# A change to a kernel

A Trainium2 kernel in Tile. Each change is traced through the code before it is run; then its result is given, and at the end why.

## The inputs

From the reference program:

~~~python
D_MODEL = 1024
BATCH = 1
SEQ = 2048
DEPTH = 2
GRID_W = 64
CTX_LEN = 256
N_EVEN = (DEPTH + 1) // 2
N_ODD = DEPTH // 2
NORM_EPS = 1e-6
SSD_WIDTH = D_MODEL
SSD_HEAD_DIM = 64
SSD_HEADS = SSD_WIDTH // SSD_HEAD_DIM
SSD_GROUPS = 4
SSD_STATE = 128
SSD_CONV = 5
SSD_CHUNK = 128
CONV_CH = SSD_WIDTH + 2 * SSD_GROUPS * SSD_STATE
S5_WIDTH = D_MODEL // 2
S5_GROUP = 16
S5_GROUPS = S5_WIDTH // S5_GROUP
S5_STATE = 64
DT_MIN = 1e-3
DT_MAX = 1e-1
EVEN_CUTS = [SSD_WIDTH, SSD_WIDTH + CONV_CH, SSD_WIDTH + CONV_CH + 2 * SSD_HEADS,
             SSD_WIDTH + CONV_CH + 2 * SSD_HEADS + S5_WIDTH]
EVEN_IN = EVEN_CUTS[-1] + S5_WIDTH
EVEN_OUT = SSD_WIDTH + S5_WIDTH
ATTN_HEAD_DIM = 64
ATTN_Q_HEADS = D_MODEL // ATTN_HEAD_DIM
ATTN_KV_HEADS = 4
ATTN_Q_BLOCK = 128
Q_W = ATTN_Q_HEADS * ATTN_HEAD_DIM
KV_W = ATTN_KV_HEADS * ATTN_HEAD_DIM
ODD_CUTS = [Q_W, Q_W + KV_W, Q_W + 2 * KV_W]
ODD_IN = 2 * Q_W + 2 * KV_W
ROPE_PAIRS = ATTN_HEAD_DIM // 4
ROPE_THETA = 10000.0
~~~

The reference program's inputs, by name, type and shape:

~~~text
x: float32 [1, 2048, 1024]
c: float32 [1, 1024]
ctx: float32 [1, 256, 1024]
c_ctx: float32 [1024]
ada_w: float32 [2, 1024, 3072]
ada_b: float32 [2, 3072]
ev_w_in: float32 [1, 1024, 4128]
ev_conv_w: float32 [1, 2048, 5]
ev_conv_b: float32 [1, 2048]
ev_dt_bias: float32 [1, 2, 16]
ev_a_log: float32 [1, 2, 16]
ev_d_ssd: float32 [1, 16]
ev_ssd_norm: float32 [1, 1024]
ev_lam_re: float32 [1, 2, 32, 64]
ev_lam_im: float32 [1, 2, 32, 64]
ev_log_step: float32 [1, 2, 32]
ev_b_re: float32 [1, 32, 64, 16]
ev_b_im: float32 [1, 32, 64, 16]
ev_c_re: float32 [1, 2, 32, 16, 64]
ev_c_im: float32 [1, 2, 32, 16, 64]
ev_d_s5: float32 [1, 512]
ev_glu_w: float32 [1, 512, 512]
ev_glu_b: float32 [1, 512]
ev_w_out: float32 [1, 1536, 1024]
od_w_in: float32 [1, 1024, 2560]
od_q_gain: float32 [1, 64]
od_k_gain: float32 [1, 64]
od_w_out: float32 [1, 1024, 1024]
final_gain: float32 [1024]
~~~

## The kernel

This version passes the check below. Parts that the changes do not touch are left out, as marked.

~~~python
import math
from contextlib import ExitStack
import concourse.bass as bass
import concourse.tile as tile
from concourse import mybir
from concourse._compat import with_exitstack
from concourse.masks import make_identity
F32 = mybir.dt.float32
F32R = mybir.dt.float32r
F16 = mybir.dt.float16
BF16 = mybir.dt.bfloat16
AF = mybir.ActivationFunctionType
# ... lines 13 to 25 left out
        self.ctx, self.tc, self.nc, self.I, self.S = ctx, tc, tc.nc, I, S
# ... lines 27 to 46 left out
def modulation(E, parts, width, pool, wps, bufs=2, psbufs=1, ahead=None, bank=None):
    nc, I, S = E.nc, E.I, E.S
# ... lines 49 to 92 left out
    nc, I, S, tc = E.nc, E.I, E.S, E.tc
# ... lines 94 to 275 left out
    nc, I, S = E.nc, E.I, E.S
# ... lines 277 to 403 left out
def ssd(E, keep, slots):
    nc, I, S, tc = E.nc, E.I, E.S, E.tc
# ... lines 406 to 408 left out
    with ExitStack() as outer:
# ... lines 410 to 677 left out
        with ExitStack() as ctx:
# ... lines 679 to 686 left out
            NH = 2 * NCH
# ... lines 688 to 768 left out
            for h in range(NH + 1):
                c, j = divmod(h, 2)
                live = h < NH
# ... lines 772 to 785 left out
                if live and j == 0 and c + 1 < NCH:
# ... lines 787 to 808 left out
                if live:
# ... lines 810 to 872 left out
    nc, I, S, tc = E.nc, E.I, E.S, E.tc
# ... lines 874 to 948 left out
    nc, I, S, tc = E.nc, E.I, E.S, E.tc
# ... lines 950 to 1242 left out
    nc, I, S, tc = E.nc, E.I, E.S, E.tc
# ... lines 1244 to 1635 left out
def odd_attention(E, out):
    nc, I, S, tc = E.nc, E.I, E.S, E.tc
    v, gp = nc.vector, nc.gpsimd
    with ExitStack() as ctx:
        kp = ctx.enter_context(tc.tile_pool(name="at_k", bufs=2, side="right", reuse_waits="tile"))
        sp = ctx.enter_context(tc.tile_pool(name="at_l", bufs=2, reuse_waits="tile"))
# ... lines 1642 to 1677 left out
                gp.tensor_tensor(out=vv[:, :, 65:129], in0=x, in1=vv[:, :, 0:64], op=ALU.subtract)
            else:
                v.scalar_tensor_tensor(out=vv[:, :, 65:129], in0=x, scalar=E.vscale[:, 0:1], in1=vv[:, :, 0:64],
                                       op0=ALU.mult, op1=ALU.subtract)
        OW = {}
        def out_weights(u, b):
            n = u - 1
            k, half = divmod(n, 2)
            if b == 0 and half == 1 and 0 <= k + 1 < KC:
                OW[k + 1] = sp.tile([P, DM], F32, tag=("oh", "ol")[k % 2], name="wr", bufs=1)
                nc.sync.dma_start(out=OW[k + 1], in_=I["od_wo"][:, k + 1])
            if b == 0 and n == 0:
                for w in ("wh", "wl"):
                    W[w] = (wp if w == "wh" else vp).tile([P, KC, DM], F32R, tag=w, name=w)
            if b == 2 and 0 < n <= 2 * KC:
                kk, h = divmod(n - 1, 2)
                cs = slice(h * 512, h * 512 + 512)
                split_raw(nc, v, W["wh"][:, kk, cs], W["wl"][:, kk, cs], OW[kk][:, cs])
            if b == 2 and 0 <= n < 2 * KC:
                cs = slice(half * 512, half * 512 + 512)
                gp.tensor_tensor(out=OW[k][:, cs], in0=OW[k][:, cs], in1=gate[:, cs], op=ALU.mult)
        QT = [None] * 16
        UN = {}
        todo, small = {}, []
        def unit(u):
            return u // 16, (u // 4) % 4, u % 4
        def s_step(u, b):
            qt, kv, hh = unit(u)
            if b == 0:
                if hh == 0 and u // 4 + 1 < 64:
                    load_q(u // 4 + 1)
                UN[u] = dict(mx=kp.tile([P, 8], F32, tag="mx", name="mx", bufs=4), st=[None] * NTH)
            U, Q = UN[u], QB[u // 4]
            st = U["st"][b] = pp.tile([P, TH], F32, tag=f"st{b}", name="st", bufs=2)
            mx = U["mx"]
            ps = sps.tile([P, 1024], F32, tag="s", name="s", bufs=2)
            for c0, n in ((0, 512), (512, TH - 512)):
                for i in range(2):
                    nc.tensor.matmul(ps[:, c0:c0 + n], Q[:, hh % 2, i, hh // 2], KS[kv][:, b * TH + c0:b * TH + c0 + n],
                                     start=(i == 0), stop=(i == 1))
            v.tensor_tensor_reduce(out=st, in0=ps[:, :TH], in1=zero.to_broadcast([P, TH]), scale=1.0,
                                   scalar=NEG if b == 0 else mx[:, b - 1:b], op0=ALU.add, op1=ALU.max,
                                   accum_out=mx[:, b:b + 1])
            if b == NTH - 1:
                v.tensor_scalar(out=mx[:, 6:7], in0=mx[:, b:b + 1], scalar1=-1.0, scalar2=LOGP, op0=ALU.mult, op1=ALU.add)
        def exp_step(u, b):
            st = UN[u]["st"][b]
            nc.scalar.activation(out=st, in_=st, func=AF.Exp, bias=UN[u]["mx"][:, 6:7])
        def n_step(u, b):
            n = DCH[b] * P
            nat = UN[u]["nat", b] = pp.tile([P, 2, n], F16, tag=f"nat{b}", name="nat", bufs=2)
            p = UN[u]["st"][b][:, :n]
            gp.tensor_scalar(out=nat[:, 0], in0=p, scalar1=1.0, scalar2=0.0, op0=ALU.mult, op1=ALU.add)
            gp.tensor_tensor(out=nat[:, 1], in0=p, in1=nat[:, 0], op=ALU.subtract)
        def d_step(u, b):
            T = UN[u]["T", b] = pp.tile([P, 2 * DCH[b], P], F16, tag=f"T{b}", name="T", bufs=2)
            nc.sync.dma_start_transpose(out=T, in_=UN[u]["nat", b].rearrange("p a c -> p (a c)"))
        def t_step(u):
            pt = UN[u]["pt"] = tps.tile([P, TCH, P], F32, tag="tp", name="tp")
            for j, c in enumerate(range(DCH[0] + DCH[1], NS)):
                b, k = divmod(c, TH // P)
                nc.tensor.transpose(pt[:, j], UN[u]["st"][b][:, k * P:(k + 1) * P], E.ident)
        def split_step(u):
            hi, lo = [pp.tile([P, TCH, P], F16, tag=n, name=n, bufs=2) for n in ("hi", "lo")]
            pt = UN[u]["pt"]
            nc.scalar.activation(out=hi, in_=pt, func=AF.Copy)
            UN[u]["hl"] = hi, lo
        def lower_step(u):
            hi, lo = UN[u]["hl"]
            v.tensor_tensor(out=lo, in0=UN[u]["pt"], in1=hi, op=ALU.subtract)
        def pv_step(u, g):
            qt, kv, hh = unit(u)
            if g == 0:
                UN[u]["pv"] = sps.tile([P, 130], F32, tag="pv", name="pv", bufs=1)
            pv = UN[u]["pv"]
            c0, n = ((0, DCH[0]), (DCH[0], DCH[1]), (DCH[0] + DCH[1], TCH))[g]
            for k in range(n):
                c = c0 + k
                if g < 2:
                    hi, lo = [UN[u]["T", g][:, i * n + k, :] for i in range(2)]
# ... lines 1758 to 1764 stand in the diff
                    else:
                        nc.tensor.matmul(pv[:, 0:65], lo, V2[:, c, kv, 0:65], start=False, stop=False)
        def pv_end(u):
            qt, kv, hh = unit(u)
            pv = UN[u]["pv"]
            if u % 16 == 3:
                QT[qt] = sp.tile([P, DM], F32, tag="o", name="o", bufs=1)
            if u % 16 == 0:
                SG[qt] = sp.tile([P, DM], F32, tag="sg", name="sg", bufs=1)
                nc.sync.dma_start(out=SG[qt], in_=S["sg"][qt * P:(qt + 1) * P, :])
            if hh == 0:
                QR[kv % 2] = sp.tile([P, 4, 130], F32, tag="r", name="r")
            R = QR[kv % 2]
            nc.scalar.activation(out=R[:, hh, 0:129], in_=pv[:, 0:129], func=AF.Copy)
            if hh == 3:
                oc = QT[qt][:, kv * 256:(kv + 1) * 256].rearrange("p (h d) -> p h d", d=HD)
                rs = sp.tile([P, 4, 1], F32, tag="rs", name="rs")
                v.reciprocal(rs, R[:, :, 64:65])
                of = QT[qt][:, kv * 256:(kv + 1) * 256]
                sgk = SG[qt][:, kv * 256:(kv + 1) * 256]
                small.extend([
                    lambda: gp.tensor_tensor(out=oc, in0=R[:, :, 0:64], in1=R[:, :, 65:129], op=ALU.add),
                    lambda: gp.tensor_tensor(out=oc, in0=oc, in1=rs.to_broadcast([P, 4, HD]), op=ALU.mult),
                    lambda: gp.tensor_tensor(out=of, in0=of, in1=sgk, op=ALU.mult)])
            del UN[u]
            if u % 16 == 15:
                finish(qt, u + 1)
        def finish(qt, w):
            qc = slice(qt * P, (qt + 1) * P)
            o = QT[qt]
            F = {}
            def tr(q):
                if q == 0:
                    F["oh"] = sp.tile([P, KC, P], F32R, tag="oh", name="oh", bufs=1)
                    F["ol"] = sp.tile([P, KC, P], F32R, tag="ol", name="ol", bufs=1)
                pt = sps.tile([P, 512], F32, tag="po", name="pt", bufs=1)
                for k in range(4):
                    kk = 4 * q + k
                    nc.tensor.transpose(pt[:, k * P:(k + 1) * P], o[:, kk * P:(kk + 1) * P], E.ident)
                ks = slice(4 * q, 4 * q + 4)
                p4 = pt.rearrange("p (k t) -> p k t", t=P)
                nc.scalar.activation(out=F["oh"][:, ks], in_=p4, func=AF.Copy)
                sub_lo(v, F["ol"][:, ks], p4, F["oh"][:, ks])
            def mm(c, k):
                cs = slice(c * 512, (c + 1) * 512)
                if c == 0 and k == KC // 2:
                    F["h"] = sp.tile([P, DM], F32, tag="h", name="h", bufs=1)
                    nc.sync.dma_start(out=F["h"], in_=S["h"][NCTX + qt * P:NCTX + (qt + 1) * P, :])
                if k == 0:
                    F["po"] = sps.tile([P, 512], F32, tag="po", name="po", bufs=1)
                po, oh, ol = F["po"], F["oh"], F["ol"]
                wh, wl = W["wh"][:, k, cs], W["wl"][:, k, cs]
                nc.tensor.matmul(po, oh[:, k], wh, start=(k == 0), stop=False)
                nc.tensor.matmul(po, oh[:, k], wl, start=False, stop=False)
                nc.tensor.matmul(po, ol[:, k], wh, start=False, stop=(k == KC - 1))
                if k == KC - 1:
                    v.tensor_tensor(out=F["h"][:, cs], in0=po, in1=F["h"][:, cs], op=ALU.add)
            def norm():
                F["r"] = rms_rstd(E, sp, F["h"].rearrange("p (k c) -> p k c", c=P), DM, "fr", F["oh"])
            def end(c):
                h, cs = F["h"], slice(c * 512, (c + 1) * 512)
                nc.scalar.activation(out=h[:, cs], in_=h[:, cs], func=AF.Copy, scale=F["r"])
                v.tensor_tensor(out=h[:, cs], in0=h[:, cs], in1=fg[:, cs], op=ALU.mult)
# ... lines 1828 to 1834 stand in the diff
        NU = 256
        load_keys(0)
        load_values()
        todo[-1, 0] = [lambda: load_keys(1)]
        todo[-1, 1] = [lambda: nc.sync.dma_start(out=gate, in_=S["gate"][1, 0:1].broadcast_to([P, DM]))]
        todo[0, 2] = [lambda: gp.tensor_scalar(out=gate, in0=gate, scalar1=E.vscale[:, 1:2], scalar2=0.0,
                                               op0=ALU.mult, op1=ALU.add)]
        todo[1, 1] = [lambda: load_keys(2)]
        todo[2, 1] = [lambda: nc.sync.dma_start(out=fg, in_=I["final_gain"].broadcast_to([P, DM]))]
        todo[4, 1] = [lambda: load_keys(3)]
        for i in range(-2 * NTH, (NU + 2) * NTH):
            u, b = divmod(i, NTH)
            if 0 <= i + VSTEP < NS // 3:
                values(i + VSTEP)
            out_weights(u, b)
            live = lambda w: 0 <= w < NU
            if live(u + 2):
# ... lines 1852 to 1868 stand in the diff
                lower_step(u)
            if small:
                small.pop(0)()
            for f in todo.pop((u, b), []):
                f()
        for k in sorted(todo):
            for f in todo[k]:
                f()
SCRATCH = {
    "aT": (KC, P, T), "uT": (512, T), "un": (T, 512), "xn": (T, 1024), "bn": (T, 512),
    "bT": (512, T), "cT": (512, T), "dtT": (32, T),
    "gate": (2, 2, DM), "acs": (2, NCH, 16, P), "y": (T, 1024), "sb": (NCH, P, 1024), "s5o": (512, T),
    "ssdr": (P, 4, 2 * NCH * 16), "E": (NG, 16, ESZ), "s5r": (P, sum(w for _, w in S5R)), "y5": (T, 512), "h": (T, 1024),
    "q": (16, NKV, P, 2, 2, P), "kh": (256, T), "kl": (256, T), "v": (T, 256), "sg": (2048, 1024),
}
@with_exitstack
def tile_hybrid(ctx, tc, I, out, phases=None, preload=None, dumps=None):
    nc = tc.nc
    on = lambda p: phases is None or p in phases
    dpool = ctx.enter_context(tc.tile_pool(name="scratch", bufs=1, space=DRAM, reuse_waits="tile"))
    S = {k: dpool.tile(list(s), F32, tag=k, name=k) for k, s in SCRATCH.items()}
    for k, ap in (preload or {}).items():
        nc.sync.dma_start(out=S[k], in_=ap)
    E = Env(ctx, tc, I, S)
    const = ctx.enter_context(tc.tile_pool(name="const", bufs=1, reuse_waits="tile"))
    E.const = const
    E.ident = const.tile([P, P], F32, tag="ident", name="ident")
    make_identity(nc, E.ident)
    E.mhalf = const.tile([P, 1], F32, tag="mhalf", name="mhalf")
    nc.gpsimd.memset(E.mhalf, -0.5)
    E.vscale = const.tile([P, 2], F32, tag="vscale", name="vscale")
    E.sc = const.tile([P, KC, 2], F32, tag="sc", name="sc")
    E.col0 = const.tile([P, 2, KC, 2], F32, tag="col0", name="col0")
    E.col1 = const.tile([P, 2, KC, 2], F32, tag="col1", name="col1")
    nc.sync.dma_start(out=E.sc, in_=I["cc"])
    nc.scalar.activation(out=E.sc, in_=E.sc, func=AF.Silu)
    with ExitStack() as start:
        steps = []
        if on("M"):
            mp = start.enter_context(tc.tile_pool(name="mod_s", bufs=2, reuse_waits="tile"))
            mps = start.enter_context(tc.tile_pool(name="mod_p", bufs=2, space=PSUM, reuse_waits="tile"))
        parameters = s5_parameters(E) if on("S") else iter(())
        next(parameters, None)
        if on("M"):
            steps = modulation(E, [(0, 0, 2 * DM, E.col0)], 512, mp, mps, 4, 2, 2)
        next(parameters, None)
        for f in steps:
            f()
        for _ in parameters:
            pass
    early = ctx.enter_context(ExitStack())
    with tc.tile_pool(name="dts", bufs=1, side="right", reuse_waits="tile") as dts:
        finish = lambda: None
        if on("A"):
            finish = even_projections(E, dts.tile([P, 512], F32, tag="dt", name="dt"))
        slots = Slots(early.enter_context(tc.tile_pool(name="slots", bufs=1, reuse_waits="tile")))
        if on("S"):
            s5(E, finish, slots)
        else:
            finish()
    if on("N") and not on("S"):
        with tc.tile_pool(name="mod_s", bufs=2, reuse_waits="tile") as mp, tc.tile_pool(name="mod_p", bufs=2, space=PSUM, reuse_waits="tile") as mps:
            for f in late_modulation(E, mp, mps):
                f()
    if on("B") and not on("S"):
        with tc.tile_pool(name="pr_s", bufs=1, reuse_waits="tile") as mp, tc.tile_pool(name="pr_p", bufs=2, space=PSUM, reuse_waits="tile") as mps:
            for _ in ssd_prepare(E, mp, lambda: mps.tile([P, 288], F32, tag="pv", name="prep")):
                pass
    with ExitStack() as keep:
        last = ssd(E, keep, slots) if on("B") else [lambda: None] * 3
        early.close()
        if on("C"):
            even_output_odd_projections(E, last, keep)
        else:
            for f in last:
                f()
    if on("F"):
        odd_attention(E, out)
    for k, ap in (dumps or {}).items():
        nc.sync.dma_start(out=ap, in_=S[k])
# ... lines 1949 to 2002 left out
    arrays, I = {}, {}
    for name, a in _prep(inputs).items():
        arrays[f"in_{name}_dram"] = a
        I[name] = nc.dram_tensor(f"in_{name}_dram", a.shape, mybir.dt.from_np(a.dtype), kind="ExternalInput").ap()
# ... lines 2007 to 2011 left out
~~~

## The check

Each version is built for the chip and then run in the instruction-level simulator with its race detector on. The run must end, and the outputs must be finite and agree with the reference within bounds. A version can fail by a data race, a semaphore race, a deadlock, NaN or inf, wrong values, a read of memory that it has not written, or a refusal by the build. The simulator fills memory that was never written with NaN and refuses most reads of bytes that still belong to an earlier tile. Tile gives a tile its slot at its first write; tiles of one tag take their slots in the order in which the code first writes them, while other ready work may be reordered; a deadlock over slots is found when the kernel is built. The race detector takes semaphore waits and drains, with what follows from them, as order. Queue order serves between TensorE's matmuls and transposes, except in the row-tile case below; on another engine it does not order a compute instruction's write after an earlier compute instruction's read, whatever the distance. It also counts as data races, when nothing orders them, two engines on one PSUM bank and 32-partition quadrant, reads included; two matmuls from different row tiles of one tiling mode into one bank and quadrant; and two Pool instructions in which different Q7 cores both read or both write the same 16 partitions, the cores being counted from each operand's start partition. A wait on an engine's compute instruction covers its earlier compute instructions. Most reads of SBUF or PSUM bytes last written under another tensor's name are refused, padding included.

## Change 1, to the kernel above

~~~diff
--- before.py
+++ after.py
@@ -1758,7 +1758,7 @@
                 else:
                     hi, lo = [t[:, k] for t in UN[u]["hl"]]
                 first = g == 0 and k == 0
-                end = g == 2 and k == n - 1
+                end = g == 1 and k == n - 1
                 for w in (0, 1) if first else (1, 0) if k == n - 1 else (0, 1):
                     if w == 0:
                         nc.tensor.matmul(pv[:, 0:129], hi, V2[:, c, kv, 0:129], start=first, stop=end)
@@ -1828,7 +1828,7 @@
             def store():
                 nc.sync.dma_start(out=out[qc, :], in_=F["h"])
             products = [lambda c=c, k=k: mm(c, k) for c in range(2) for k in range(KC)]
-            at = [(w + 1, 2), (w + 2, 2)] + [(w + j, 2) for j in range(3, 17)] + [(w + 6, 1), (w + 12, 1)]
+            at = [(w + 1, 2), (w + 2, 1)] + [(w + j, 1) for j in range(3, 17)] + [(w + 6, 2), (w + 12, 2)]
             at = sorted(at) + [(w + 17, 1), (w + 18, 1), (w + 19, 1), (w + 20, 1)]
             for k, f in zip(at, [lambda: tr(0), lambda: tr(1)] + products + [norm, lambda: end(0), lambda: end(1), store]):
                 todo.setdefault(k, []).append(f)
@@ -1852,17 +1852,17 @@
                 s_step(u + 2, b)
             if b == 1 and live(u):
                 split_step(u)
-            if b == 2 and live(u - 1):
+            if b == 1 and live(u - 1):
                 pv_end(u - 1)
             if live(u + 1):
                 exp_step(u + 1, b)
                 if b < NTH - 1:
                     n_step(u + 1, b)
+            if b == 0 and live(u - 1):
+                for g in (0, 2, 1):
+                    pv_step(u - 1, g)
             if b == 0 and live(u):
                 t_step(u)
-            if live(u - 1):
-                for g in ((0,), (1, 2), ())[b]:
-                    pv_step(u - 1, g)
             if live(u + 1) and b < NTH - 1:
                 d_step(u + 1, b)
             if b == 1 and live(u):
~~~

### Trace

1. Hunks.
 - `end` moves from `g == 2` to `g == 1`: the stop flag on PSUM tile `pv` (tag `pv`, bufs=1).
 - `at`: `tr(1)` and most `mm` move from slot (.,2) to (.,1). Two extra products go to (w+6,2) and (w+12,2). This touches tags `po`, `oh`, `ol`, `h`.
 - Main loop: `pv_end(u - 1)` runs at b=1, not 2. All three `pv_step` groups run at b=0 in order 0, 2, 1, before `t_step(u)`.

2. Is the accumulation group still well formed? The first matmul is g=0, k=0, w=0 with `start=first` over `pv[:, 0:129]`. Its `lo` partner then writes 0:65 with `start=False`. Group 2 follows with `end` False throughout. Group 1 ends at k=n-1 in order (1, 0), so the w=0 matmul carries stop and is the last issued. There is one start per unit, in one bank. By the Trainium skill's PSUM page only the first matmul clears the written bits, and later ones add where bits are set. The sum is the same set of terms. Closed.

3. Are the operands of unit u-1 ready at (u,0)? `T[0]` and `T[1]` come from `d_step` at (u-2,0) and (u-2,1). `hl` is filled by `split_step(u-1)` and `lower_step(u-1)` at (u-1,1). All precede (u,0). For u=1: T of unit 0 at i=-3 and -2, hi/lo at i=1, pv at i=3. Closed.

4. Do slots still rotate? `d_step(u+1,0)` at (u,0) takes the T0 slot of u-1, and stands after the `pv_step` calls. `d_step(u+1,1)` at (u,1) takes T1 of u-1, also read by then. `hi`/`lo` of u+1 are written at (u+1,1), after the reads of u-1. `pv` of u-1 is first written at (u,0), and `pv_end(u-2)`, its last reader, is at (u-1,1). `t_step(u)` rewrites `tp`, whose last reader `lower_step(u-1)` is at (u-1,1). No request waits on a release written later.

5. Does `del UN[u]` come too early? `pv_end(u-1)` at (u,1) follows all `pv_step(u-1)` calls at (u,0). The other calls name u, u+1 and u+2. First trip: `pv_end(0)` at (1,1). Last: `pv_end(255)` at (256,1), inside the loop, which runs through u=257. Closed.

6. Do `small`, `SG` and `QT` hold? `pv_end(15)` at (16,1) appends three operations, popped at (16,1), (16,2), (17,0). `pv_end(16)` at (17,1) takes the single `sg` slot by DMA, one iteration after the last `sgk` read. `tr(0)` at (17,2) reads `o` after all three. `o` of the next block is first written by the operations added in `pv_end(19)` at (20,1), after `tr(1)` at (18,1). Middle of a block: `pv_end(7)` at (8,1) finds `small` empty, since three of twelve pops are used. Closed.

7. Is the `at` list the right length and order? 2 + 14 + 2 + 4 = 22 keys against 2 + 16 + 1 + 2 + 1 = 22 functions. For w=16, sorted: (17,2), (18,1), (19,1)…(22,1), (22,2), …(28,1), (28,2), …(32,1), then (33..36,1). Product index 4, `mm(0,4)`, falls at (22,2) and takes `h`; the next block takes it at (38,2), after `store` at (36,1). `po` goes tr(0), tr(1), c=0, c=1, and the next `tr(0)` comes at (33,2). `norm` at (33,1) uses `F["oh"]` before that `tr(0)` takes a new `oh`. For w=256, the rest runs from `sorted(todo)` in order.

8. Do `oh`/`ol` clash with `OW`? The last `OW[7]` read is `split_raw` at n=16, that is (17,2), called in `out_weights` before the `todo` of that iteration runs `tr(0)`. `W` is complete there, and the first `mm` is at (19,1). Closed.

9. Is `V2` complete when groups 1 and 2 of unit 0 run at i=3 instead of 4? `values(i + VSTEP)` runs for indices 0 to 5 (NS = 18 if T = 2304). The last, 5, is at i = 5 - VSTEP, earlier in the iteration than `pv_step`. That is in time if VSTEP is at least 2. With i starting at -6, complete coverage needs VSTEP at most 6, and the old schedule needed at least 1. Only the value 1 would fail; its definition is left out, so this stays a possible read of unwritten memory, not a finding.

10. Are engines and banks legal? No new operand appears. Two engines meet on the `pv` bank only through `pv_end`'s ScalarE copy, a tracked dependency in both directions, as with `po` and `tp`.

11. Weighing: no printed line yields a fault. The riskiest new access is the early read of `V2` at i=3, safe for every admissible VSTEP except 1. Next comes the `sg` refill at (17,1), closed by the third pop at (17,0). The forecast is a pass.

Verdict before the run: it passes the check (chance of passing: 88 in 100).

### Result

The version passed the check. It also gave the right result on a Trainium2 chip.

## Why change 1 passed

A near version deadlocked:

~~~text
DeadlockException: Deadlock detected!
Tile oh_22708 (needed by I-22715, InstActivation from kernel.py::1806) is waiting for a slot of tag 'oh' (without tag= or offset=, a tile's tag is its name) of pool 'at_l' (bufs=1); all of that tag's slots are held by wr_22347.
If the tiles on a line above must be live at the same time, raise bufs= for their tag or give some of them another tag.
  line 2008, in kernel: with _tile.TileContext(nc) as tc:
~~~

From that version to this one:

~~~diff
--- before.py
+++ after.py
@@ -1829,5 +1829,5 @@
                 nc.sync.dma_start(out=out[qc, :], in_=F["h"])
             products = [lambda c=c, k=k: mm(c, k) for c in range(2) for k in range(KC)]
-            at = [(w + 1, 1), (w + 2, 1)] + [(w + j, 1) for j in range(3, 17)] + [(w + 6, 2), (w + 12, 2)]
+            at = [(w + 1, 2), (w + 2, 1)] + [(w + j, 1) for j in range(3, 17)] + [(w + 6, 2), (w + 12, 2)]
             at = sorted(at) + [(w + 17, 1), (w + 18, 1), (w + 19, 1), (w + 20, 1)]
             for k, f in zip(at, [lambda: tr(0), lambda: tr(1)] + products + [norm, lambda: end(0), lambda: end(1), store]):
~~~

The change could most easily have broken at tag `oh` of pool `at_l`, which has `bufs=1`. `out_weights` gives that slot to the weight tile `OW[7]` (k = 6 picks `"oh"`). Its last reader is `split_raw` under `if b == 2 and 0 < n <= 2 * KC`, at n = 16, which is u = 17, b = 2. For the first block w = 16, so `(w + 1, 2)` places `tr(0)` at (17, 2). In that iteration `out_weights(u, b)` runs before `todo.pop((u, b), [])`, so the last read of `wr` is written before the first write of the new `oh`.

The near version differs only in `(w + 1, 1)`. There the ScalarE copy into `oh` is written at (17, 1), one iteration ahead of that `split_raw`. The message names this pair: `oh_22708`, needed by an InstActivation, waits while `wr_22347` holds the only slot. That `wr_22347` is `OW[7]` is likely, since it is the last `wr` tile of the tag. The message does not print the rest of the cycle, and the body of `split_raw` is left out.

The deciding rule, from the code and the message: with one slot, and an engine held to the written order (`tc.manual_schedule`), every reader of the old tile on that engine must be written before the new tile's first write on it.

Later blocks meet no `wr`, because `OW` is used only up to n = 16.

The trace in hindsight. The forecast was right. Step 8 decided it: it placed the last `OW[7]` read at (17,2), inside `out_weights`, ahead of the `todo` call that runs `tr(0)`. Step 11 ranked the `V2` read and the `sg` refill as riskiest instead; the near version's message points to `oh`.

Recounted: 22 keys for 22 functions, first `mm` at (19,1), `mm(0,4)` at (22,2).

Step 9 rested on left-out lines (`VSTEP`); given its ranges the pass settles that doubt, so the value is not 1. Step 4 did not trace the `st` slots, whose code order against `t_step` the change leaves alone.

To carry over. When a change moves the first write of a tile to an earlier trip, and its tag has one slot shared with another tile, find the last reader of that other tile and check that the code writes it first, including the call order inside the same trip.
